# A change to a kernel

A Trainium2 kernel in Tile. Each change is traced through the code before it is run; then its result is given, and at the end why.

## The inputs

From the reference program:

~~~python
D_MODEL = 1024
BATCH = 1
SEQ = 2048
DEPTH = 2
DEC_BATCH = 1
DEC_SEQ = 64
PAST_LEN = 1024
CHUNK = 64
Q_BLOCK = 128
ROPE_THETA = 500000.0
RMS_EPS = 1e-6
NEG_INF = -1e30
N_AB_LAYERS = (DEPTH + 1) // 2
N_C_LAYERS = DEPTH // 2
A_HEADS = 8
A_NOPE = 64
A_ROPE = 32
A_QK = A_NOPE + A_ROPE
A_V = 64
A_Q_RANK = 384
A_KV_RANK = 256
A_WIDTH = A_HEADS * A_V
A_SCALE = A_QK ** -0.5
B_HEADS = 8
B_HEAD_DIM = 64
B_WIDTH = B_HEADS * B_HEAD_DIM
B_PAST_CHUNKS = 8
B_BAND = B_PAST_CHUNKS * CHUNK
B_MAX_REL = 128
B_SCALE = B_HEAD_DIM ** -0.5
C_HEADS = 16
C_KV_HEADS = 2
C_GROUP = C_HEADS // C_KV_HEADS
C_HEAD_DIM = 64
C_WIDTH = C_HEADS * C_HEAD_DIM
C_WINDOW = 128
C_PAST_CHUNKS = C_WINDOW // CHUNK
C_ROT = C_HEAD_DIM // 4
C_SCALE = C_HEAD_DIM ** -0.5
AB_SIZES = (A_Q_RANK, A_KV_RANK, A_ROPE, A_WIDTH, B_WIDTH, B_WIDTH, B_WIDTH, B_WIDTH)
AB_IN = A_Q_RANK + A_KV_RANK + A_ROPE + A_WIDTH + 4 * B_WIDTH
C_IN = 2 * C_WIDTH + 2 * C_KV_HEADS * C_HEAD_DIM
~~~

The reference program's inputs, by name, type and shape:

~~~text
x_prompt: float32 [1, 2048, 1024]
x_sample: float32 [1, 64, 1024]
cache_a_ckv: float32 [1, 1, 1024, 256]
cache_a_krope: float32 [1, 1, 1024, 32]
cache_b_k: float32 [1, 1, 512, 8, 64]
cache_b_v: float32 [1, 1, 512, 8, 64]
cache_c_k: float32 [1, 1, 128, 2, 64]
cache_c_v: float32 [1, 1, 128, 2, 64]
ab_pre_norm: float32 [1, 1024]
ab_post_norm: float32 [1, 1024]
ab_w_in: float32 [1, 1024, 3232]
ab_q_norm: float32 [1, 384]
ab_kv_norm: float32 [1, 256]
ab_w_uq: float32 [1, 384, 768]
ab_w_ukv: float32 [1, 256, 1024]
ab_rel_bias: float32 [1, 8, 257]
ab_w_out: float32 [1, 1024, 1024]
c_pre_norm: float32 [1, 1024]
c_post_norm: float32 [1, 1024]
c_w_in: float32 [1, 1024, 2304]
c_sinks: float32 [1, 16]
c_w_out: float32 [1, 1024, 1024]
~~~

## The kernel

This version passes the check below. Parts that the changes do not touch are left out, as marked.

~~~python
from contextlib import ExitStack
import concourse.bass as bass
import concourse.tile as tile
from concourse import mybir
from concourse._compat import with_exitstack
F32 = mybir.dt.float32
F32R = mybir.dt.float32r
I32 = mybir.dt.int32
AF = mybir.ActivationFunctionType
ALU = mybir.AluOpType
AX = mybir.AxisListType
PSUM = bass.MemoryType.PSUM
DRAM = bass.MemoryType.DRAM
SEQ, DS, PAST, DM = 2048, 64, 1024, 1024
T = SEQ + DS
TK = T + PAST
# ... lines 17 to 30 left out
def tok_tiles(c0, n):
    r = []
    o = 0
    while o < n:
# ... lines 35 to 39 left out
    nb = -(-w // most)
# ... lines 41 to 51 left out
def kernel_body(ctx, tc, a, o, upto=5):
    nc = tc.nc
    S = K()
    dma = nc.sync.dma_start
    def f(x):
        return x.bitcast(F32)
# ... lines 58 to 60 left out
    sG = scratch("sG", [1024, T])
    sQA = [scratch(f"sQA{i}", [512, T]) for i in range(2)]
    sQR = [scratch(f"sQR{i}", [8, 32, T]) for i in range(2)]
    sKA = [scratch(f"sKA{i}", [512, TK]) for i in range(2)]
    sKR = scratch("sKR", [128, TK])
    sVA = scratch("sVA", [8, SEQ, 128])
    sVS = scratch("sVS", [PAST + DS, 512])
    sQB = [scratch(f"sQB{i}", [512, SEQ]) for i in range(2)]
    sKB = [scratch(f"sKB{i}", [512, SEQ]) for i in range(2)]
    sVB = scratch("sVB", [8, SEQ, 128])
    sM = scratch("sM", [512, T])
    sMB = scratch("sMB", [512, T])
    sH = scratch("sH", [T, 1024])
    sKC = scratch("sKC", [128, 2, 2, T])
    sVC = scratch("sVC", [17 * 128, 256])
    sQC = [scratch(f"sQC{i}", [16, 64, T]) for i in range(2)]
    sGC = scratch("sGC", [1024, T])
# ... lines 78 to 80 left out
    qbs = const.tile([128, 4, DS], F32, name="qbs")
    kbs = const.tile([128, 4, DS], F32, name="kbs")
    vbs = const.tile([DS, 512], F32, name="vbs")
    small = ctx.enter_context(tc.tile_pool(name="small", bufs=4))
    def pools(st, side):
        def pool(name, bufs, space=None):
            if space is not None:
                return st.enter_context(tc.tile_pool(name=name, bufs=bufs, space=space, reuse_waits="tile"))
            return st.enter_context(tc.tile_pool(name=name, bufs=bufs, side=side, reuse_waits="tile"))
# ... lines 90 to 138 left out
        for t0, off, r in tok_tiles(c0, n):
# ... lines 140 to 154 left out
    def phase1():
        with ExitStack() as st:
# ... lines 157 to 166 left out
            def x_chunk(c0, n):
                return norm_chunk(px, xin, pt, lambda t0, r: a["x_prompt"][t0:t0 + r] if t0 < SEQ else a["x_sample"],
# ... lines 169 to 208 left out
            def ckv(W, X, c0, n, cT, base):
                krs = ev.tile([128, 512], F32R, name="ev")
                for t0, off, r in tok_tiles(c0, n):
# ... lines 212 to 231 left out
                    dst_c, dst_k = (o[2], o[3]) if t0 < SEQ else (o[8], o[9])
                    q0 = t0 if t0 < SEQ else 0
# ... lines 234 to 240 left out
            def cached(W):
                for half in range(2):
# ... lines 243 to 255 left out
                    dma(sKR[:, T + half * 512:T + half * 512 + 512], f(krs))
                    ukv(W, cT, 0, T + half * 512, 512)
                    for i in range(4):
                        ukv_v(W, cT, i * 128, None, 128, DS + half * 512 + i * 128)
# ... lines 260 to 304 left out
            def vb(W, X, c0, n, h0):
                for t0, off, r in tok_tiles(c0, n):
                    p = pm.tile([128, 512], F32, name="pm")
                    mm3(p[:r, :256], lambda x, k: X[:, x, k, off:off + r], lambda y, k: W[:, y, k, :], KT)
                    if t0 < SEQ:
# ... lines 310 to 312 left out
                    if SEQ - 512 <= t0 < SEQ:
                        e = ev.tile([128, 256], F32, name="ev")
                        copy(e, p[:, :256])
                        dma(o[5][t0 - SEQ + 512:t0 - SEQ + 640, h0 * 64:h0 * 64 + 256], e)
            def rows_out(p, w, row0, dst, c0):
                pass
            def fs(W, X, jj, c0, n, kind, j):
# ... lines 320 to 327 left out
                m = min(n, SEQ - c0)
# ... lines 329 to 332 left out
                if kind == "k" and c0 + n > SEQ - 512:
                    s0 = max(c0, SEQ - 512)
                    e = ev.tile([128, 512], F32, name="ev")
                    copy(e[:, :n - (s0 - c0)], p[:, s0 - c0:n])
                    for t0, off, r in tok_tiles(s0, c0 + n - s0):
# ... lines 338 to 341 left out
                        if t0 < SEQ:
                            dst = o[4][t0 - SEQ + 512:t0 - SEQ + 512 + r]
# ... lines 344 to 360 left out
            for hf in range(2):
# ... lines 362 to 370 left out
                for t0, off, r in tok_tiles(hb, HLEN[hf]):
                    ukv_v(W, cT, off, t0, r, 0 if t0 >= SEQ else None)
# ... lines 373 to 391 left out
    def phase2():
        with ExitStack() as st:
            pool = pools(st, "right")
            one, hd, qp = pool("one2", 1), pool("hd", 2), pool("qp2", 3)
            pp, ppt, ot, sc = pool("pp", 6), pool("ppt", 6), pool("ot", 2), pool("sc", 3)
            ps_s, ps_t, ps_o = pool("ps_s", 4, space=PSUM), pool("ps_t", 3, space=PSUM), pool("ps_o", 1, space=PSUM)
            KR = one.tile([128, TK], F32R, name="KR")
            mask = one.tile([128, 576], F32, name="mask")
            nc.gpsimd.memset(mask, 0.0)
            nc.gpsimd.memset(mask[0:64, 512:576], NEG)
            def load_head(h):
                H = K()
# ... lines 404 to 415 left out
                H.VS = hd.tile([128, 9, 64], F32, name="VS")
                dma(H.VS[:, 0:8], sVS[0:1024, r0:r0 + 64].rearrange("(b p) x -> p b x", p=128))
                dma(H.VS[:64, 8], sVS[1024:1088, r0:r0 + 64])
                return H
            def load_q(H, q0, n):
                Q = qp.tile([128, 3, 256], F32R, name="Q")
                r0 = H.h * 64
                for half in range(2):
                    for s in range(2):
                        dma(f(Q[half * 64:half * 64 + 64, s, :n]), sQA[half ^ s][r0:r0 + 64, q0:q0 + n])
                for qd in range(4):
                    dma(f(Q[qd * 32:qd * 32 + 32, 2, :n]), sQR[qd % 2][H.h, :, q0:q0 + n])
                return Q
            class Unit:
                def __init__(self, h, i):
# ... lines 431 to 434 left out
                    if self.sample:
                        self.r, self.k0, self.w = DS, SEQ, DS + PAST
                        self.Q, self.qo = load_q(self.H, SEQ, DS), 0
                        self.rsum = rs[:DS, 16, h % 2:h % 2 + 1]
                    else:
                        if i % 2 == 0:
                            self.H.Q = load_q(self.H, i * 128, 256)
                        self.r, self.k0, self.w = 128, 0, (i + 1) * 128
                        self.Q, self.qo = self.H.Q, (i % 2) * 128
# ... lines 444 to 448 left out
                def score(self, j):
# ... lines 450 to 452 left out
                    for x in range(3):
                        rhs = (self.H.KA if x < 2 else KR)[:, self.k0 + o0:self.k0 + o0 + n]
                        nc.tensor.matmul(s[:r, :n], self.Q[:, x, self.qo:self.qo + r], rhs, start=(x == 0), stop=(x == 2))
# ... lines 456 to 463 left out
                def exp(self, j):
                    if j == 0:
                        self.P = pp.tile([128, 2048], F32, name="P")
                        self.se = sc.tile([128, 4], F32, name="se", bufs=6) if self.nb > 1 else None
                    o0, n = self.parts[j]
                    r = self.r
                    acc = self.rsum if self.nb == 1 else self.se[:r, j:j + 1]
                    nc.scalar.activation(self.P[:r, o0:o0 + n], self.s.pop(j)[:r, :n], AF.Exp, bias=self.m[:r, 6:7],
                                         accum_out=acc)
# ... lines 473 to 479 left out
                def turn(self, b0):
                    i, e = self.i, self.i % 2
                    if e == 0:
                        self.H.PT[b0] = ppt.tile([128, 2, 4, 256], F32R, name="PT")
                    elif b0 not in self.H.PT:
                        self.H.PT[b0] = ppt.tile([128, 2, 4, 256], F32R, name="PT")
                        nc.gpsimd.memset(f(self.H.PT[b0][:, :, 0, 0:128]), 0.0)
                    PT = self.H.PT[b0]
# ... lines 488 to 493 left out
                    def low():
# ... lines 495 to 499 left out
                    if e == 1:
                        self.H.PT.pop(b0)
                    return low
            avq, late, extra = [], [], []
            accs = {}
            def av(task):
                h, i, b0, cnt, PT = task
                H = heads[h]
                if b0 == 0 and i % 4 == 1:
                    accs[h] = ps_o.tile([128, 2, 256], F32, name="acc")
                acc = accs[h]
                for b in range(cnt):
                    for x in range(2):
                        nc.tensor.matmul(acc[:, (i // 2) % 2], H.V[:, b0 + b], PT[:, x, b], start=(b0 + b == 0 and x == 0),
                                         stop=(b0 + b == i and x == 1))
                if b0 + cnt == i + 1 and i % 4 == 3:
                    OT = state[h // 2][0]
                    orow = slice((h % 2) * 64, (h % 2) * 64 + 64)
                    def evac():
                        tbm = sc.tile([64, 512], F32, name="tbm", bufs=2)
                        copy(tbm, acc[64:128].rearrange("p a q -> p (a q)"))
                        nc.vector.tensor_tensor(OT[orow, (i - 3) * 128:(i + 1) * 128],
                                                acc[0:64].rearrange("p a q -> p (a q)"), tbm, op=ALU.add)
                    late.append(evac)
            def sample_av(H, P):
                PT = ppt.tile([128, 9, DS], F32, name="PT")
                for b0, nb in ((0, 8), (8, 1)):
                    t = ps_t.tile([128, 8, DS], F32, name="t")
                    kk = 128 if nb == 8 else 64
                    for b in range(nb):
                        nc.tensor.transpose(t[:kk, b], P[:DS, (b0 + b) * 128:(b0 + b) * 128 + kk], ident[:DS, :DS])
                    copy(PT[:kk, b0:b0 + nb], t[:kk, :nb])
                acc = ps_o.tile([128, 2, 256], F32, name="acc")
                for b in range(9):
                    kk = 128 if b < 8 else 64
                    nc.tensor.matmul(acc[:64, 0, :DS], H.VS[:kk, b], PT[:kk, b], start=(b == 0), stop=(b == 8))
                return acc
            def finish(hp, OT, rs):
                ri = sc.tile([128, 17, 2], F32, name="ri", bufs=2)
                def piece(b0):
# ... lines 540 to 542 left out
                    c0, c1 = b0 * 128, min(T, (b0 + nb) * 128)
                    G = ot.tile([128, 512], F32, name="G")
                    dma(G[:, :c1 - c0], sG[hp * 128:hp * 128 + 128, c0:c1])
# ... lines 546 to 552 left out
                    nc.gpsimd.tensor_tensor(OT[:, c0:c1], OT[:, c0:c1], G[:, :c1 - c0], op=ALU.mult)
# ... lines 554 to 560 left out
            def open_step(st_):
                h, blocks = st_
                if blocks[0] == 0:
                    if h == 0:
                        heads[0] = load_head(0)
                    if h % 2 == 0:
                        state[h // 2] = (ot.tile([128, T], F32, name="OT"), sc.tile([128, 17, 2], F32, name="rsum", bufs=2))
# ... lines 568 to 570 left out
                return [Unit(h, i) for i in blocks]
            cur = open_step(steps[0])
            with tc.manual_schedule(engines={mybir.EngineType.PE, mybir.EngineType.DVE, mybir.EngineType.Activation}):
                for u in cur:
                    for j in range(u.nb):
                        u.score(j)
                for n in range(len(steps)):
                    nxt = open_step(steps[n + 1]) if n + 1 < len(steps) else []
                    for u in cur:
                        for j in range(u.nb):
                            u.exp(j)
                        u.sums()
                    pend, late = late, []
                    S_ = [(u, j) for u in nxt for j in range(u.nb)]
                    T_ = [(u, b0) for u in cur for b0 in u.groups()]
# ... lines 586 to 588 left out
                    while js < ns or jt < nt:
                        if js < ns and (jt >= nt or js - LEAD < (jt * ns) / max(nt, 1)):
                            S_[js][0].score(S_[js][1])
                            js += 1
                            if lows:
                                lows.pop(0)()
# ... lines 595 to 598 left out
                        else:
                            if len(lows) >= 3:
                                lows.pop(0)()
# ... lines 602 to 605 left out
                    if extra:
                        extra.pop(0)()
                    if cur[0].sample:
                        while avq:
                            av(avq.pop(0))
                        for fn in late:
                            fn()
                        late = []
                        h = cur[0].h
                        a_s = sample_av(cur[0].H, cur[0].P)
                        OT = state[h // 2][0]
                        late.append(lambda h=h, OT=OT, a_s=a_s: copy(OT[(h % 2) * 64:(h % 2) * 64 + 64, SEQ:T], a_s[:64, 0, :DS]))
                        if h % 2 == 1:
                            extra += finish(h // 2, *state[h // 2])
                    else:
                        keep = 0 if cur[0].i % 2 == 0 and len(cur) == 1 else AV_KEEP
                        while len(avq) > keep:
                            av(avq.pop(0))
                    cur = nxt
                for fn in late + extra:
                    fn()
    def load_wout(J, W, wk, src):
        sv = src.rearrange("(k p) c -> p k c", p=128)
        for k in range(KT):
            R = wk.tile([128, DM], F32, name="z", bufs=2)
            dma(R, sv[:, k])
            yield
            copy(W[:, 0, k], R)
            nc.gpsimd.tensor_tensor(W[:, 1, k], R, W[:, 0, k], op=ALU.subtract)
            if k % 2:
                yield
        J.loaded = True
    def out_proj(bank, wk, M, W, r, res, g_post):
# ... lines 639 to 641 left out
        for c in range(2):
            cs = slice(c * 512, c * 512 + 512)
            p = bank()
            for k in range(KT):
# ... lines 646 to 648 left out
                yield 1
            copy(z[:r, cs], p[:r])
            nc.scalar.activation(sq[:r], z[:r, cs], AF.Square, accum_out=ss[:r, c:c + 1])
        def tail():
            nc.gpsimd.tensor_tensor(ss[:r, 0:1], ss[:r, 0:1], ss[:r, 1:2], op=ALU.add)
            y = rstd_of(ss[:r, 0:1], r, DM, nc.gpsimd)
            yield
            yield
            for c in range(2):
                cs = slice(c * 512, c * 512 + 512)
                nc.vector.scalar_tensor_tensor(z[:r, cs], z[:r, cs], y, g_post[:r, cs], op0=ALU.mult, op1=ALU.mult)
                yield
            nc.gpsimd.tensor_tensor(res[:r], z[:r], res[:r], op=ALU.add)
            yield
        return tail()
    def projections(J, wk, W, g_post, put):
        while True:
            if not J.ready or not J.loaded:
# ... lines 667 to 672 stand in the diff
                put(t0, r, x)
            J.tails.add(store())
            J.done += 1
    def jobs(banks):
        J = K()
        J.loaded, J.ready, J.made, J.done, J.banks, J.n, J.credit = False, [], 0, 0, banks, 0, 0.0
        J.side, J.tails, J.load, J.samp = Fill(), Fill(), Fill(), Fill()
        def bank():
            p, n = J.banks[J.n % len(J.banks)]
            J.n += 1
            return p.tile([128, 512], F32, name=n)
        def pump(rate):
            J.credit += rate
            while J.credit > 0:
                next(J.proj)
                J.credit -= 1
# ... lines 689 to 695 stand in the diff
        def __init__(self):
            self.q = []
        def add(self, g):
            self.q.append(g)
        def pump(self, n):
            while n > 0 and self.q:
                try:
                    next(self.q[0])
                    n -= 1
                except StopIteration:
                    self.q.pop(0)
        def drain(self):
            self.pump(10 ** 9)
    ORDERED = {mybir.EngineType.PE, mybir.EngineType.DVE, mybir.EngineType.Activation}
    def phase3():
        with ExitStack() as st:
            pool = pools(st, "left")
            hd, one, ppt, pp = pool("hd3", 2), pool("one3", 1), pool("ppt3", 1), pool("pp3", 3)
# ... lines 714 to 718 left out
            bias = one.tile([128, 8, 640], F32, name="bias")
            def build_bias():
                E = scratch("sE", [8, 768])
                e8 = pp.tile([128, 640], F32, name="P")
# ... lines 723 to 729 left out
                for h in range(8):
                    b = pp.tile([128, 640], F32, name="P")
# ... lines 732 to 740 left out
            for i in range(NPT):
                PT = ppt.tile([128, 2, 6, 256], F32R, name=f"PT{i}")
# ... lines 743 to 746 left out
            def load_head(quad, h):
                H = K()
# ... lines 749 to 752 left out
                H.Q = hd.tile([128, 2, 512], F32R, name="Q")
                H.K = hd.tile([128, 1024], F32R, name="K")
                H.V = hd.tile([128, 8, 128], F32R, name="V")
                for half in range(2):
                    for s in range(2):
                        dma(f(H.Q[half * 64:half * 64 + 64, s]), sQB[half ^ s][r0:r0 + 64, q0:q0 + 512])
# ... lines 759 to 761 left out
            class Unit:
# ... lines 763 to 778 left out
                def score(self):
# ... lines 780 to 785 left out
                    for c in range(nb):
                        for x in range(2):
                            nc.tensor.matmul(s[:, c, :n], H.Q[:, x, q:q + 128], H.K[:, k0 + c * n:k0 + c * n + n],
# ... lines 789 to 793 left out
                def exp(self):
                    nb, n = self.nb, self.n
                    self.P = pp.tile([128, 640], F32, name="P")
                    nc.scalar.activation(self.P[:, :self.w].rearrange("p (c n) -> p c n", c=nb), self.s[:, :nb, :n], AF.Exp,
                                         bias=self.m[:, 1:2], accum_out=self.rsum)
# ... lines 799 to 801 left out
                def turn(self, g):
# ... lines 803 to 807 left out
                    PT = self.PT = self.H.PT
# ... lines 809 to 815 left out
                def av(self, half):
                    nblk, off = self.nblk, self.off
                    if half == 0 and self.j == 1:
                        accs[self.quad, self.h] = ps_o.tile([128, 2, 256], F32, name="acc")
                    acc = accs[self.quad, self.h][:, self.j // 2]
                    for b in range(half * (nblk // 2), nblk // 2 if half == 0 else nblk):
                        for x in range(2):
                            nc.tensor.matmul(acc, self.H.V[:, self.base - self.H.b0 + b], self.PT[:, x, off + b],
                                             start=(b == 0 and x == 0), stop=(b == nblk - 1 and x == 1))
                def out(self):
                    OT, rs = OTs[self.quad, self.h // 2]
                    acc = accs.pop((self.quad, self.h))
                    h = self.h
                    tbm = sc.tile([64, 512], F32, name="tbm", bufs=2)
                    copy(tbm, acc[64:128].rearrange("p a q -> p (a q)"))
                    nc.vector.tensor_tensor(OT[(h % 2) * 64:(h % 2) * 64 + 64], acc[0:64].rearrange("p a q -> p (a q)"), tbm,
                                            op=ALU.add)
                    if h % 2 == 1:
                        J.side.add(finish(h // 2, OT, rs, self.quad * 512, 512, [self.quad * 4 + d for d in range(4)], h == 7))
            def finish(hp, OT, rs, t0, n, blocks, last=False):
# ... lines 836 to 838 left out
                G = ot.tile([128, 512], F32, name="G")
                dma(G[:, :n], sG[512 + hp * 128:640 + hp * 128, t0:t0 + n])
                rb = sc.tile([128, 4, 2, 64], F32, name="rb", bufs=1)
                nc.gpsimd.tensor_copy(rb[:, :nb], ri[:, :nb, :, None].to_broadcast([128, nb, 2, 64]))
                yield
                yield
# ... lines 845 to 848 left out
                nc.gpsimd.tensor_tensor(OT[:, :n], OT[:, :n], G[:, :n], op=ALU.mult)
                dma(sMB[hp * 128:hp * 128 + 128, t0:t0 + n], OT[:, :n])
                if last:
                    for d in range(0, n, 128):
                        J.load.add(token_tile(t0 + d, min(128, n - d)))
            def token_tile(t0, r):
# ... lines 855 to 858 left out
                dma(x[:r], a["x_prompt"][t0:t0 + r] if t0 < SEQ else a["x_sample"])
                yield
                yield
                while J.made - J.done >= 2:
                    yield
# ... lines 864 to 867 left out
                yield
                yield
                J.ready.append((MM, x, t0, r))
            def sample():
                rs = sc.tile([128, 1, 2], F32, name="rss", bufs=2)
                nc.gpsimd.memset(rs, 1.0)
                for hp in range(4):
                    KS = hd.tile([128, 576], F32, name="KS", bufs=1)
# ... lines 876 to 878 left out
                    VS = kc[:, 1].rearrange("p (b c) -> p b c", b=4)
                    dma(VS, a["cache_b_v"][:, hp * 128:hp * 128 + 128].rearrange("(b p) c -> p b c", p=128))
                    yield
# ... lines 882 to 884 left out
                    copy(KS[:, 0:512], t.rearrange("p b c -> p (b c)"))
                    nc.gpsimd.tensor_copy(KS[:, 512:576], kbs[:, hp])
                    OT = ot.tile([128, DS], F32, name="OTs", bufs=1)
                    for hh in range(2):
                        h = 2 * hp + hh
                        hr = slice(hh * 64, hh * 64 + 64)
                        yield
                        s = ps_s.tile([128, 2, 512], F32, name="s")
                        for c in range(2):
                            nc.tensor.matmul(s[:64, c, :288], qbs[hr, hp], KS[hr, c * 288:c * 288 + 288], start=True, stop=True)
# ... lines 895 to 899 left out
                        P = pp.tile([128, 640], F32, name="P")
                        nc.scalar.activation(P[:64, :576].rearrange("p (c n) -> p c n", c=2), s[:64, :, :288], AF.Exp,
                                             bias=m[:64, 1:2], accum_out=rs[:64, 0, hh:hh + 1])
                        yield
# ... lines 904 to 907 left out
                        PT = sc.tile([128, 5, 64], F32, name="PTs", bufs=1)
                        copy(PT[:, 0:4], t[:, 0:4])
                        copy(PT[:64, 4], t[:64, 4])
                        yield
                        acc = ps_t.tile([128, 512], F32, name="t")
                        for b in range(5):
                            V = VS[:, b, hr] if b < 4 else vbs[:, h * 64:h * 64 + 64]
                            nc.tensor.matmul(acc[:64, :64], V, PT[:128 if b < 4 else 64, b], start=(b == 0), stop=(b == 4))
                        copy(OT[hr, :64], acc[:64, :64])
                    yield
                    J.side.add(finish(hp, OT, rs, SEQ, DS, [0], hp == 3))
            units = [(quad, h, j) for quad in range(4) for h in range(8) for j in range(4)]
            heads, OTs, accs = {}, {}, {}
            cur = Unit(*units[0])
# ... lines 922 to 924 left out
            with tc.manual_schedule(engines=ORDERED):
                build_bias()
                cur.score()
                cur.exp()
                J.samp.add(sample())
                J.load.add(load_wout(J, W, wk, a["ab_w_out"]))
                avs, late = [], None
                for n, u in enumerate(units):
                    nxt = Unit(*units[n + 1]) if n + 1 < len(units) else None
                    if nxt:
                        nxt.score()
                    lows, gs = [], cur.groups()
                    if late:
                        late()
                        late = None
                    for q in range(2):
                        J.pump(RATE3 / 3)
                        if q < len(gs):
                            lows.append(cur.turn(gs[q]))
                    if avs:
                        v, half = avs.pop(0)
                        v.av(half)
                        if half and v.j == 3:
                            late = v.out
                    J.pump(RATE3 / 3)
                    for fn in lows:
                        fn()
                    if nxt:
                        nxt.exp()
                    if cur.j % 2 == 1:
                        avs += [(cur, 0), (cur, 1)]
                    J.rest()
                    cur = nxt
                for v, half in avs:
                    v.av(half)
                v.out()
                J.banks += [(ps_t, "t"), (ps_o, "acc")]
                while J.done < 17:
                    J.rest()
                    J.pump(4)
                J.side.drain()
                J.tails.drain()
    def phase4():
        with ExitStack() as st:
# ... lines 969 to 986 left out
            def kv(W, X, c0, n):
                for t0, off, r in tok_tiles(c0, n):
# ... lines 989 to 1009 left out
                    dma(sVC[t0:t0 + r], f(v2[:r]).rearrange("p g a d -> p (g a d)"))
                    k2 = ev.tile([128, 2, 2, 128], F32R, name="k2", bufs=2)
                    k_stack(kt, r, k2, 0)
                    dma(sKC[:, :, :, t0:t0 + r], f(k2[:, :, :, :r]))
                    if t0 >= SEQ - 128:
                        vo = ev.tile([128, 128], F32, name="vo", bufs=2)
                        copy(vo[:r], p[:r, 128:256])
                        for dk, src in ((0, kt[:r, :, 0]), (1, vo[:r])):
                            dst = o[6 + dk] if t0 < SEQ else o[12 + dk][64:128]
# ... lines 1019 to 1021 left out
            def cached():
# ... lines 1023 to 1025 left out
                k_stack(kt, 128, S.KCS, 0)
# ... lines 1027 to 1029 left out
                copy(S.VCS[:, :, 0], pv)
                nc.vector.tensor_tensor(S.VCS[:, :, 1], pv, S.VCS[:, :, 0], op=ALU.subtract)
# ... lines 1032 to 1039 left out
            for hf in range(2):
                for col, specs in pieces:
                    w = 256 if specs == ["kv"] else 128 * len(specs)
                    W = load_w(pw, raw, w_in[:, col:col + w], KT, w, SLOT)
                    for ci, (c0, n) in enumerate(HALVES[hf]):
# ... lines 1045 to 1051 left out
                        for jj, j in enumerate(specs):
# ... lines 1053 to 1055 left out
                            if j >= 8:
                                e = ev.tile([128, 512], F32, name="ev")
                                nc.scalar.activation(e[:, :n], p[:, :n], AF.Silu)
                                dma(sGC[(j - 8) * 128:(j - 7) * 128, c0:c0 + n], e[:, :n])
                            elif j >= 2:
# ... lines 1061 to 1064 left out
                                for x, q in ((0, hi), (1, lo)):
                                    dma(sQC[x][:, 8 * j:8 * j + 8, c0:c0 + n], f(q[:, :n]))
                            elif j == 1:
# ... lines 1068 to 1071 left out
                                nc.vector.tensor_mul(t[0][:, :n], x1[:, :n], cs[:, 0, :n])
                                nc.vector.tensor_mul(t[1][:, :n], x2[:, :n], cs[:, 1, :n])
                                nc.vector.tensor_mul(t[2][:, :n], x2[:, :n], cs[:, 0, :n])
                                nc.vector.tensor_mul(t[3][:, :n], x1[:, :n], cs[:, 1, :n])
                                for i, op in ((0, ALU.subtract), (1, ALU.add)):
                                    u, v = t[2 * i], t[2 * i + 1]
                                    nc.gpsimd.tensor_tensor(u[:, :n], u[:, :n], v[:, :n], op=op)
                                    hi = ev.tile([128, 512], F32R, name="ev")
                                    copy(hi[:, :n], u[:, :n])
                                    lo = ev.tile([128, 512], F32R, name="ev")
                                    nc.gpsimd.tensor_tensor(lo[:, :n], u[:, :n], hi[:, :n], op=ALU.subtract)
                                    for x, q in ((0, hi), (1, lo)):
                                        dma(sQC[x][:, 8 * i:8 * i + 8, c0:c0 + n], f(q[:, :n]))
                        if specs[-1] == 15 and hf == 0:
                            build(HALVES[1][ci])
# ... lines 1087 to 1093 stand in the diff
            J = jobs([(ps_p, "proj")])
            J.open = 0
            mask = one.tile([128, 256], F32, name="mask")
            nc.gpsimd.memset(mask, 0.0)
            nc.gpsimd.memset(mask[0:64, 192:256], NEG)
            nc.gpsimd.memset(mask[64:128, 0:64], NEG)
            zero = one.tile([128, 1], F32, name="zero")
            nc.gpsimd.memset(zero, 0.0)
            sink = row_bcast(one, a["c_sinks"], 16, "sink")
            nsink = one.tile([128, 16], F32, name="nsink")
            nc.vector.tensor_scalar(nsink, sink, -1.0, None, op0=ALU.mult)
            ssink = one.tile([128, 8], F32, name="ssink")
            nssink = one.tile([128, 8], F32, name="nssink")
            for e in range(2):
                nc.vector.tensor_copy(ssink[e * 64:e * 64 + 64], sink[e * 64:e * 64 + 64].rearrange("p (j e) -> p j e", e=2)[:, :, e])
            nc.vector.tensor_scalar(nssink, ssink, -1.0, None, op0=ALU.mult)
            class Soft:
# ... lines 1111 to 1124 left out
                def exp(self, cs):
                    m, w = self.m, self.w
                    if cs[0] == 0:
                        self.P = pp.tile([128, 4, 256], F32, name="P")
                    for c in cs:
                        nc.scalar.activation(self.P[:, c, :w], self.s[:, c, :w], AF.Exp, bias=m[:, 1, c:c + 1],
                                             accum_out=m[:, 0, c:c + 1])
                    if cs[-1] == 3:
                        nc.scalar.activation(m[:, 2], m[:, 2], AF.Exp)
                        nc.gpsimd.tensor_tensor(self.rsum, m[:, 0], m[:, 2], op=ALU.add)
                def turn(self, k0, kk):
# ... lines 1136 to 1138 left out
                    PT = ppt.tile([128, 2, 512], F32R, name="PT")
                    copy(PT[:kk, 0], t[:kk])
                    return PT, lambda: lo_of(PT[:kk, 1], t[:kk], PT[:kk, 0])
            def values(acc, PT, V, kk, first, last):
                for x in range(2):
                    nc.tensor.matmul(acc, V, PT[:kk, x], start=(first and x == 0), stop=(last and x == 1))
            def gate(OT, ri, G, t0, r):
# ... lines 1146 to 1156 left out
                yield
                for g in range(2):
# ... lines 1159 to 1163 left out
                    if r == 128:
                        nc.vector.tensor_tensor(OT[:, js], OT[:, js], tv, op=ALU.mult)
                    else:
                        for e in range(2):
                            er = slice(e * 64, e * 64 + 64)
                            nc.vector.tensor_tensor(OT[er, js, :r], OT[er, js, :r], tv[er, :, er], op=ALU.mult)
                    yield
                nc.gpsimd.tensor_tensor(OT[:, :, :r], OT[:, :, :r], G[:, :, :r], op=ALU.mult)
                while J.made - J.done >= 2:
                    yield
                J.made += 1
                MM = ot.tile([128, 2, KT, 128], F32R, name="MM", bufs=2)
                yield
                copy(MM[:, 0, :, :r], OT[:, :, :r])
                nc.gpsimd.tensor_tensor(MM[:, 1, :, :r], OT[:, :, :r], MM[:, 0, :, :r], op=ALU.subtract)
# ... lines 1179 to 1192 stand in the diff
                    self.lo = max(0, i - 1)
                    self.nb = i - self.lo + 1
# ... lines 1195 to 1201 stand in the diff
                    while J.open >= 2:
                        J.rest()
                        J.pump(1)
                    J.open += 1
                    self.OT = ot.tile([128, 8, 128], F32, name="OT", bufs=2)
                    self.rs = sc.tile([128, 2, 2, 4], F32, name="rsum", bufs=2)
            class Unit(Soft):
                def __init__(self, i, g, e):
                    if (g, e) == (0, 0):
                        blocks[i] = Block(i)
                    self.B, self.g, self.e = blocks[i], g, e
                    self.tasks = []
                def start(self):
                    B, g, e, w = self.B, self.g, self.e, self.B.w
                    hs = slice(g * 8 + e, g * 8 + 8, 2)
                    self.score(lambda c: B.Q[:, g * 8 + 2 * c + e], [(w, [B.KC[:, g, x, :w] for x in range(2)])],
                               mask[:, 256 - w:256], w, sink[:, hs], nsink[:, hs], B.rs[:, g, e])
                def av(self):
                    acc = self.acc = ps_o.tile([128, 512], F32, name="acc")
                    for b, PT in enumerate(self.tasks):
                        values(acc, PT, self.B.VC[:, b, self.g], 128, b == 0, b == self.B.nb - 1)
                def out(self):
                    B, g, e = self.B, self.g, self.e
                    tbm = sc.tile([64, 512], F32, name="tbm", bufs=2)
                    copy(tbm, self.acc[64:128])
                    nc.vector.tensor_tensor(B.OT[e * 64:e * 64 + 64, g * 4:g * 4 + 4].rearrange("p j q -> p (j q)"),
                                            self.acc[0:64], tbm, op=ALU.add)
                    if (g, e) == (1, 1):
                        ri = sc.tile([128, 2, 2, 4], F32, name="ri", bufs=2)
# ... lines 1231 to 1249 stand in the diff
                    PT0, low = u.turn(0, 128)
# ... lines 1251 to 1260 stand in the diff
                    tv = tbm.rearrange("p (j e q) -> p j e q", e=2, q=64)
                    for e in range(2):
                        nc.vector.tensor_tensor(OT[e * 64:e * 64 + 64, g * 4:g * 4 + 4], av[:, :, e], tv[:, :, e], op=ALU.add)
                    yield
                ri = sc.tile([128, 2, 4], F32, name="ris", bufs=1)
                nc.vector.reciprocal(ri, rs)
                J.side.add(gate(OT, ri, G, SEQ, DS))
            units = [(i, g, e) for i in range(16) for g in range(2) for e in range(2)]
            blocks = {}
            cur = Unit(*units[0])
            W = wo.tile([128, 2, KT, DM], F32R, name="Wo")
# ... lines 1272 to 1304 stand in the diff
                    J.pump(4)
                J.side.drain()
                J.tails.drain()
    phase1()
    if upto >= 2:
        phase2()
    if upto >= 3:
        phase3()
    if upto >= 4:
        keep = ctx.enter_context(tc.tile_pool(name="keep", bufs=1, side="right", reuse_waits="tile"))
        S.KCS = keep.tile([128, 2, 2, 128], F32R, name="KCS")
        S.VCS = keep.tile([128, 2, 2, 64], F32R, name="VCS")
        phase4()
    if upto >= 5:
        phase5()
    elif upto == 3:
        dma(o[0], sH[0:SEQ])
        dma(o[1], sH[SEQ:T])
# ... lines 1323 to 1330 left out
def _rope_tables(np):
    pos = np.concatenate([np.arange(SEQ), PAST + np.arange(DS)]).astype(np.float32)
# ... lines 1333 to 1338 left out
    pad = np.zeros((2, 17 * 128 - T, 16), np.float32)
    kr = np.concatenate([ca, pad], 1).reshape(2, 17, 128, 16).transpose(2, 1, 0, 3)
    pad = np.zeros((2, 17 * 128 - T, 8), np.float32)
# ... lines 1342 to 1345 left out
def arrange(np, inputs):
    x = {k: np.asarray(v) for k, v in inputs.items()}
    a = {}
    a["x_prompt"] = x["x_prompt"].reshape(SEQ, DM)
    a["x_sample"] = x["x_sample"].reshape(DS, DM)
# ... lines 1351 to 1393 left out
~~~

## The check

Each version is built for the chip and then run in the instruction-level simulator with its race detector on. The run must end, and the outputs must be finite and agree with the reference within bounds. A version can fail by a data race, a semaphore race, a deadlock, NaN or inf, wrong values, a read of memory that it has not written, or a refusal by the build. The simulator fills memory that was never written with NaN and refuses most reads of bytes that still belong to an earlier tile. Tile gives a tile its slot at its first write; tiles of one tag take their slots in the order in which the code first writes them, while other ready work may be reordered; a deadlock over slots is found when the kernel is built.

## Change 1, to the kernel above

~~~diff
--- before.py
+++ after.py
@@ -667,6 +667,8 @@
                 yield 0
                 continue
             MM, x, t0, r = J.ready.pop(0)
+            while len(J.tails.q) >= 2:
+                J.tails.pump(1)
             tail = yield from out_proj(J.bank, wk, MM, W, r, x, g_post)
             def store(tail=tail, t0=t0, r=r, x=x):
                 yield from tail
@@ -689,7 +691,7 @@
         def rest():
             J.load.pump(1)
             (J.side if J.side.q else J.samp).pump(1)
-            J.tails.pump(1)
+            J.tails.pump(2)
         J.bank, J.pump, J.rest = bank, pump, rest
         return J
     class Fill:
@@ -1087,7 +1089,7 @@
     def phase5():
         with ExitStack() as st:
             pool = pools(st, "left")
-            qp, one, pp, ppt = pool("qp5", 2), pool("one5", 1), pool("pp5", 3), pool("ppt5", 4)
+            qp, one, pp, ppt = pool("qp5", 2), pool("one5", 1), pool("pp5", 3), pool("ppt5", 5)
             ot, sc, wo, wk = pool("ot5", 2), pool("sc5", 3), pool("wo5", 1), pool("wk5", 1)
             ps_s, ps_t = pool("ps_s5", 2, space=PSUM), pool("ps_t5", 2, space=PSUM)
             ps_o, ps_p = pool("ps_o5", 1, space=PSUM), pool("ps_p5", 1, space=PSUM)
@@ -1179,14 +1181,6 @@
                 J.open -= r == 128
                 yield
                 J.ready.append((MM, x, t0, r))
-            def load(t0, r):
-                Q = qp.tile([128, 16, 128], F32R, name="Q")
-                Qv = Q.rearrange("p h t -> p (h t)")[:, :16 * r].rearrange("p (h t) -> p h t", h=16)
-                for x in range(2):
-                    dma(f(Qv[x * 64:x * 64 + 64]), sQC[x][:, :, t0:t0 + r].rearrange("h d t -> d h t"))
-                G = qp.tile([128, 8, 128], F32, name="G", bufs=2)
-                dma(G[:, :, :r], sGC[:, t0:t0 + r].rearrange("(j p) t -> p j t", p=128))
-                return Q, G
             class Block:
                 def __init__(self, i):
                     self.i = i
@@ -1195,7 +1189,12 @@
                     self.w = self.nb * 128
                     self.KC = qp.tile([128, 2, 2, 256], F32R, name="KC")
                     dma(f(self.KC[:, :, :, :self.w]), sKC[:, :, :, self.lo * 128:i * 128 + 128])
-                    self.Q, self.G = load(i * 128, 128)
+                    t0 = i * 128
+                    self.Q = qp.tile([128, 16, 128], F32R, name="Q")
+                    for x in range(2):
+                        dma(f(self.Q[x * 64:x * 64 + 64]), sQC[x][:, :, t0:t0 + 128].rearrange("h d t -> d h t"))
+                    self.G = qp.tile([128, 8, 128], F32, name="G")
+                    dma(self.G, sGC[:, t0:t0 + 128].rearrange("(j p) t -> p j t", p=128))
                     self.VC = qp.tile([128, 2, 2, 128], F32R, name="VC")
                     dma(f(self.VC[:, :self.nb]).rearrange("p b g x -> p b (g x)"),
                         sVC[self.lo * 128:i * 128 + 128].rearrange("(b p) x -> p b x", p=128))
@@ -1231,19 +1230,22 @@
                         nc.vector.reciprocal(ri, B.rs)
                         J.side.add(gate(B.OT, ri, B.G, B.i * 128, 128))
             def sample():
-                Q, G = load(SEQ, DS)
-                KC = qp.tile([128, 2, 2, 256], F32R, name="KC")
-                dma(f(KC[:, :, :, :DS]), sKC[:, :, :, SEQ:T])
-                VC = qp.tile([128, 2, 2, 128], F32R, name="VC")
-                dma(f(VC[:DS, 0]).rearrange("p g x -> p (g x)"), sVC[SEQ:T])
-                QS = Q.rearrange("p h t -> p (h t)")[:, :16 * DS].rearrange("p (h t) -> p h t", h=16)
+                QS = qp.tile([128, 16, DS], F32R, name="QS", bufs=1)
+                for x in range(2):
+                    dma(f(QS[x * 64:x * 64 + 64]), sQC[x][:, :, SEQ:T].rearrange("h d t -> d h t"))
+                G = qp.tile([128, 8, DS], F32, name="GS", bufs=1)
+                dma(G, sGC[:, SEQ:T].rearrange("(j p) t -> p j t", p=128))
+                KC = qp.tile([128, 2, 2, DS], F32R, name="KS", bufs=1)
+                dma(f(KC), sKC[:, :, :, SEQ:T])
+                VC = qp.tile([128, 2, 128], F32R, name="VS", bufs=1)
+                dma(f(VC[:DS]).rearrange("p g x -> p (g x)"), sVC[SEQ:T])
                 OT = ot.tile([128, 8, DS], F32, name="OTs", bufs=1)
                 rs = sc.tile([128, 2, 4], F32, name="rss", bufs=1)
                 yield
                 for g in range(2):
                     u = Soft()
                     u.score(lambda c: QS[:, g * 8 + 2 * c:g * 8 + 2 * c + 2].rearrange("p h q -> p (h q)"),
-                            [(128, [S.KCS[:, g, x] for x in range(2)]), (64, [KC[:, g, x, :DS] for x in range(2)])],
+                            [(128, [S.KCS[:, g, x] for x in range(2)]), (64, [KC[:, g, x] for x in range(2)])],
                             zero.to_broadcast([128, 192]), 192, ssink[:, g * 4:g * 4 + 4], nssink[:, g * 4:g * 4 + 4], rs[:, g])
                     u.exp([0, 1, 2, 3])
                     yield
@@ -1251,10 +1253,9 @@
                     low()
                     PT1, low = u.turn(128, 64)
                     low()
-                    yield
                     acc = ps_t.tile([128, 512], F32, name="t")
                     values(acc, PT0, S.VCS[:, g].rearrange("p a d -> p (a d)"), 128, True, False)
-                    values(acc, PT1, VC[:64, 0, g], 64, False, True)
+                    values(acc, PT1, VC[:64, g], 64, False, True)
                     tbm = sc.tile([64, 512], F32, name="tbm", bufs=2)
                     copy(tbm, acc[64:128])
                     av = acc[0:64].rearrange("p (j e q) -> p j e q", e=2, q=64)
@@ -1272,33 +1273,36 @@
             g_post = row_bcast(wo, a["c_post_norm"], DM, "g_post")
             J.proj = projections(J, wk, W, g_post, lambda t0, r, x: dma(o[0][t0:t0 + r] if t0 < SEQ else o[1], x[:r]))
             with tc.manual_schedule(engines=ORDERED):
-                cur.start()
-                cur.exp([0, 1, 2, 3])
+                us = {0: cur, 1: Unit(*units[1])}
+                us[0].start()
+                us[0].exp([0, 1, 2, 3])
+                us[1].start()
                 J.load.add(load_wout(J, W, wk, a["c_w_out"]))
                 J.load.add(sample())
                 late = None
-                for n in range(len(units)):
-                    nxt = Unit(*units[n + 1]) if n + 1 < len(units) else None
+                for n in range(len(units) + 1):
+                    cur, prv, nxt = us.get(n), us.get(n - 1), us.get(n + 1)
                     if nxt:
-                        nxt.start()
-                    if late:
-                        late()
+                        nxt.exp([0, 1, 2, 3])
+                    if n + 2 < len(units):
+                        us[n + 2] = Unit(*units[n + 2])
+                        us[n + 2].start()
                     for b in range(2):
-                        if b < cur.B.nb:
+                        low = None
+                        if cur and b < cur.B.nb:
                             PT, low = cur.turn(b * 128, 128)
                             cur.tasks.append(PT)
                         J.pump(RATE5 / 2)
-                        if b < cur.B.nb:
+                        if low:
                             low()
-                        if nxt:
-                            nxt.exp([0, 1] if b == 0 else [2, 3])
-                    cur.av()
-                    late = cur.out
+                        if b == 0 and prv:
+                            prv.av()
+                    if prv:
+                        prv.out()
+                        us.pop(n - 1)
                     if not J.loaded:
                         J.load.pump(1)
                     J.rest()
-                    cur = nxt
-                late()
                 J.banks += [(ps_t, "t"), (ps_o, "acc")]
                 while J.done < 17:
                     J.rest()
~~~

### Trace

1. Hunks in order.
   - `projections`: before `out_proj`, `while len(J.tails.q) >= 2: J.tails.pump(1)`. It touches tag "z" and is shared by phases 3 and 5.
   - `rest`: `J.tails.pump(2)`.
   - `ppt5` goes from 4 to 5 slots of "PT".
   - `load` is removed. `Block` loads Q and G itself.
   - `sample` gets its own tags "QS", "GS", "KS" and "VS", bufs=1, with new shapes.
   - One `yield` in `sample` goes, and VC loses an index.
   - The main loop runs to `len(units) + 1` with a dictionary `us`: exp one unit ahead, score two ahead, av and out one behind.

2. Does the throttle in `projections` re-enter a running generator? `J.proj` calls `J.tails.pump(1)`. The queue holds `store()` generators, which run `yield from tail` and `put`, and neither calls `J.proj`. `Fill.pump` ends when `n` reaches 0 or the queue is empty, and a finished generator is popped, so the while loop ends with one tail queued. `out_proj` writes a new z after that, so at most two z tiles are live, matching the printed `name="z", bufs=2` in `load_wout`. The allocation line inside `out_proj` is left out. `load_wout` uses the tag too, but projections yield 0 until `J.loaded`. The throttle only moves tail code earlier. Its DVE multiply reads `y`, produced by Pool from ACT sums already emitted.

3. New shapes.
   - QS is [128,16,64]. Each half receives `sQC[x][:, :, SEQ:T]` rearranged to [64,16,64], and `QS[:, 2 heads]` gives [128,128].
   - KC is [128,2,2,64] against `sKC[:, :, :, SEQ:T]`, the same shape, and `KC[:, g, x]` is [128,64].
   - VC[:64] flattens to [64,256] against 64 rows of sVC. `VC[:64, g]` is [64,128] and reads only the 64 written partitions.
   - G is [128,8,64], and `gate` reads `G[:, :, :r]` with r=64.
   - In `Block`, Q gets both 64-partition halves and G all of its [128,8,128].
   
   Every byte read has a DMA before it, and dtypes are as before.

4. Main loop, first trips. Before it: unit 0 start and exp, then unit 1 start. n=0: cur=0, prv=`us.get(-1)`=None, nxt=1. exp(1), start(2), turn(0) once since block 0 has nb=1; no av. n=1: exp(2), start(3), turn(1) for b=0, av(0), out(0), pop 0. Middle, n=6: exp(7), Unit 8 builds Block 2, start(8), turn(6), av(5), between the two turns. Last, n=64: cur and nxt are None, prv=63; `if cur and b < cur.B.nb` skips the turns, av(63) runs at b=0 and out(63) closes. All 64 units get one exp, their turns, and one av after both turns.

5. Scores in PSUM. The allocation of `s` is left out; `self.s[:, c, :w]` with four c and w up to 256 indicates 4 KiB, two banks. Two slots make four banks, and ps_t 2, ps_o 1 and ps_p 1 fill the eight. Can three scores be live? At start(n+2), unit n+1 has already had exp, so its slot is freed by ACT work earlier in program order. At `J.rest`, only n+2 awaits exp; sample's score takes the other slot and its `u.exp([0, 1, 2, 3])` follows at once. Inside `Block.__init__`, n+2 is not started yet. Two slots suffice.

6. P has three slots. In iteration n, P(n) and P(n+1) live. A sample step inside `Block.__init__`, before turn(n), makes three. A sample step at the rest of iteration n finds P(n) already turned; P(n+1), sample and P(n+2) then make three. Never four, because sample turns its P before its next exp.

7. PT has five slots. At b=0 of iteration n: two of prv and one of cur, then av(prv) frees two and cur takes its second. At rest, two of cur plus sample's two make four. Inside `Block.__init__`, prv's two plus sample's two make four. Removing the `yield` means sample's pair is consumed in the same step. This closes below the limit.

8. ps_t and ps_o. `low()` follows each turn after one `J.pump`, and the pump uses only "proj" until `J.banks +=`, after the loop. Sample's two transposes are finished by `low()` before its acc takes a "t" slot. ps_o has one slot: av(prv) writes it, `prv.out()` reads it in the same iteration, and the next av comes an iteration later. No first matmul of another group shares that bank, so the zero region that the Trainium skill's PSUM page describes clears nobody's bits.

9. Can `Block` spin forever? Block i is built at n=4i-2. Gate i-2 was added when prv=4i-5, at n=4i-4. For i=2: gate 0 added at n=4, Block 2 at n=6, `J.open`=2. The loop calls `J.rest()`, which pumps `J.side` and `J.load`, and `J.pump(1)`. `made - done` falls once `J.loaded`, and load_wout needs about 12 pumps, supplied by the loop itself. The count reaches `J.open -= r == 128`.

10. Does block i overwrite live tiles of block i-2? Q and KC: last score of unit 4i-5 at n=4i-7. VC: av(4i-5) at n=4i-4. rs: its reciprocal in out(4i-5) at n=4i-4, while exp(4i) comes at n=4i-1. OT: first write at n=4i+1, after the open loop. G differs: its DMA is written before the open loop, while gate i-2 may still read the old G. The slot is given at first write, so the DMA waits for the Pool multiply. SP and Pool are not in `ORDERED`, and that multiply needs only DVE work emitted before start(4i), so no cycle forms.

11. Could the old sharing have mattered with sample running inside the `Block` loop? Its Q, G, KC and VC no longer compete with two blocks' slots, since the tags are separate with one use each. That removes a possible slot cycle rather than adding one.

12. Space. Growth per partition: PT 4096, QS 4096, GS 2048, KS 1024, VS 1024 bytes, 12 KiB in all. Visible phase 5: qp 36 old plus 8 new, P 12, PT 20, OT, MM and OTs 26, tbm 4, Wo and g_post 68, mask 1: about 175 KiB. KCS, VCS, qbs, kbs and vbs add 7, z 8. That is 190 KiB against about 208. The x, sq, rb and remaining const tiles are left out, so the total cannot be formed. This stays an open risk.

13. Weighing. The riskiest new access is the score two units ahead; the preceding `nxt.exp([0, 1, 2, 3])` closes it by freeing a slot first, and the early Block load is closed by step 10. Slots, banks and indices all agree. What remains is a build refusal for SBUF space, possible but not shown by the printed lines. The forecast is a pass.

Verdict before the run: it passes the check (chance of passing: 73 in 100).

### Result

The version passed the check.

## Why change 1 passed

A near version deadlocked:

~~~text
DeadlockException: Deadlock detected!
Tile x_27144 (needed by I-27145, InstDMACopy from kernel.py::1147) is waiting for a slot of tag 'x' (without tag= or offset=, a tile's tag is its name) of pool 'wk5' (bufs=2); all of that tag's slots are held by x_26606, x_26977.
Tile VC_26694 (needed by I-26695, InstDMACopy from kernel.py::1238) is waiting for a slot of tag 'VC' (without tag= or offset=, a tile's tag is its name) of pool 'qp5' (bufs=2); all of that tag's slots are held by VC_26472, VC_26685.
[cut]
~~~

From that version to this one (the hunks that bear on the fault; 6 others are left out):

~~~diff
--- before.py
+++ after.py
@@ -1180,12 +1182,4 @@
                 yield
                 J.ready.append((MM, x, t0, r))
-            def load(t0, r):
-                Q = qp.tile([128, 16, 128], F32R, name="Q")
-                Qv = Q.rearrange("p h t -> p (h t)")[:, :16 * r].rearrange("p (h t) -> p h t", h=16)
-                for x in range(2):
-                    dma(f(Qv[x * 64:x * 64 + 64]), sQC[x][:, :, t0:t0 + r].rearrange("h d t -> d h t"))
-                G = qp.tile([128, 8, 128], F32, name="G", bufs=2)
-                dma(G[:, :, :r], sGC[:, t0:t0 + r].rearrange("(j p) t -> p j t", p=128))
-                return Q, G
             class Block:
                 def __init__(self, i):
@@ -1232,10 +1231,13 @@
                         J.side.add(gate(B.OT, ri, B.G, B.i * 128, 128))
             def sample():
-                Q, G = load(SEQ, DS)
-                KC = qp.tile([128, 2, 2, 256], F32R, name="KC")
-                dma(f(KC[:, :, :, :DS]), sKC[:, :, :, SEQ:T])
-                VC = qp.tile([128, 2, 2, 128], F32R, name="VC")
-                dma(f(VC[:DS, 0]).rearrange("p g x -> p (g x)"), sVC[SEQ:T])
-                QS = Q.rearrange("p h t -> p (h t)")[:, :16 * DS].rearrange("p (h t) -> p h t", h=16)
+                QS = qp.tile([128, 16, DS], F32R, name="QS", bufs=1)
+                for x in range(2):
+                    dma(f(QS[x * 64:x * 64 + 64]), sQC[x][:, :, SEQ:T].rearrange("h d t -> d h t"))
+                G = qp.tile([128, 8, DS], F32, name="GS", bufs=1)
+                dma(G, sGC[:, SEQ:T].rearrange("(j p) t -> p j t", p=128))
+                KC = qp.tile([128, 2, 2, DS], F32R, name="KS", bufs=1)
+                dma(f(KC), sKC[:, :, :, SEQ:T])
+                VC = qp.tile([128, 2, 128], F32R, name="VS", bufs=1)
+                dma(f(VC[:DS]).rearrange("p g x -> p (g x)"), sVC[SEQ:T])
                 OT = ot.tile([128, 8, DS], F32, name="OTs", bufs=1)
                 rs = sc.tile([128, 2, 4], F32, name="rss", bufs=1)
~~~

The easiest place to break is the sample's operand slots. `load_wout` yields 12 times and two `J.load` pumps run per iteration, so n=0 to 5 use all 12. The 13th pump comes from `J.rest()` inside `while J.open >= 2` at n=6, just after Block 2 has written its VC. Blocks 1 and 2 then hold both "VC" slots.

In the near version the sample wrote tag "VC" too: `VC = qp.tile([128, 2, 2, 128], F32R, name="VC")`. The message agrees: VC_26694, needed by I-26695, waits while VC_26472 and VC_26685 hold the slots. By the hunk header, `kernel.py::1238` is the sample's VC DMA; the holders are likely Block 1 and Block 2. Block 1's slot is freed only after `av` of unit 7, at n=8 if the near version's main loop, which is not printed, is the one above. The sample's `values(acc, PT1, ...)` is written earlier and needs VC_26694. PE is in `ORDERED`, so its program order puts `av` behind `values`: a cycle. The x_27144 wait is likely downstream; the message is cut.

Here `name="VS", bufs=1` is written once and competes with no Block, as do "QS", "GS" and "KS". The slot rule comes from Tile and the message, the order from the code. A build deadlock gives no program; this pass shows nothing measured on a chip.

The trace in hindsight. Step 11 decided it: separate tags with one use each remove "a possible slot cycle". It named the right mechanism, but briefly: it did not place the sample's start at n=6, and step 13 ranked the score two units ahead as the riskiest access instead.

Recounted: 12 yields in `load_wout`, the Block 2 build at n=6, four PT at most, 12 KiB growth, and 175 and 190 KiB sums all agree with the code. In step 9 "supplied by the loop itself" is loose: the main loop supplies the 12 pumps at n=0 to 5, and the `while J.open >= 2` loop only the 13th.

Step 5 rested on the left-out allocation of `s`, step 2 on the left-out z allocation, and step 12 on left-out tiles. The pass settles the space doubt of steps 12 and 13 and the build-time slot doubts of steps 5 to 10.

To carry over. When a helper running inside an ordered software pipeline shares tags with the main loop, find the iteration where it first writes each tag and check whether the slot's release stands later on an ordered engine than the helper's own use.
